# A change to a kernel

A Trainium2 kernel in Tile for eight cores. Each change is traced through the code before it is run; then its result is given, and at the end why.

## The inputs

From the reference program:

~~~python
D_MODEL = 1024
BATCH = 1
SEQ = 512
DEPTH = 1
ATTN_HEADS = 8
ATTN_HEAD_DIM = 64
ATTN_WIDTH = ATTN_HEADS * ATTN_HEAD_DIM
KV_LATENT = 128
IDX_HEADS = 8
IDX_HEAD_DIM = 64
TOPK_MAX = 256
Q_BLOCK = 128
POOL_WINDOWS = (2, 4, 8, 16)
POOL_GROUP = 128
POOL_WIDTH = len(POOL_WINDOWS) * POOL_GROUP
N_EXPERTS = 32
TOP_K_EXPERTS = 4
D_FF = 1024
SWIGLU_LIMIT = 7.0
SWIGLU_ALPHA = 1.702
MOE_BLOCK = 128
DEEPNORM_ALPHA = (2.0 * DEPTH) ** 0.25
DEEPNORM_BETA = (8.0 * DEPTH) ** -0.25
LN_EPS = 1e-5
N_MOD = 6
IN_SIZES = (ATTN_WIDTH, KV_LATENT, IDX_HEADS * IDX_HEAD_DIM, IDX_HEAD_DIM, IDX_HEADS, POOL_WIDTH, 2 * D_MODEL)
IN_COLS = sum(IN_SIZES)
kernel_name = 'hybrid_dsa_pool_moe_deepnorm_block'
_drawn_inputs = setup_float32
def setup_float32(seed: int = 0) -> dict:
    key = jax.random.key(0)
    ks = jax.random.split(key, 24)
    f32 = jnp.float32
    L, D, E, F, R = DEPTH, D_MODEL, N_EXPERTS, D_FF, KV_LATENT
    nrm = lambda k, shape, s: jax.random.normal(k, shape, f32) * s
    return {
        'x': nrm(ks[0], (BATCH, SEQ, D), 1.0),
        'c': nrm(ks[1], (BATCH, D), 1.0),
        'w_ada': nrm(ks[2], (L, D, N_MOD * D), 0.5 * D ** -0.5),
        'b_ada': nrm(ks[3], (L, N_MOD * D), 0.01),
        'w_in': nrm(ks[4], (L, D, IN_COLS), D ** -0.5),
        'kv_norm_g': 1.0 + nrm(ks[5], (L, R), 0.02),
        'w_uk': nrm(ks[6], (L, R, ATTN_HEADS, ATTN_HEAD_DIM), R ** -0.5),
        'w_uv': nrm(ks[7], (L, R, ATTN_HEADS, ATTN_HEAD_DIM), R ** -0.5),
        'w_pool_group': nrm(ks[8], (L, len(POOL_WINDOWS), POOL_GROUP, POOL_GROUP), POOL_GROUP ** -0.5),
        'pool_scale': 1.0 + nrm(ks[9], (L, POOL_WIDTH), 0.02),
        'w_branch_attn': nrm(ks[10], (L, ATTN_WIDTH, D), ATTN_WIDTH ** -0.5),
        'w_branch_pool': nrm(ks[11], (L, POOL_WIDTH, D), POOL_WIDTH ** -0.5),
        'w_out': nrm(ks[12], (L, D, D), D ** -0.5 * DEEPNORM_BETA),
        'ln1_g': 1.0 + nrm(ks[13], (L, D), 0.02),
        'ln1_b': nrm(ks[14], (L, D), 0.02),
        'w_router': nrm(ks[15], (L, D, E), D ** -0.5),
        'b_router': nrm(ks[16], (L, E), 0.01),
        'w_gate_up': nrm(ks[17], (L, E, D, 2 * F), D ** -0.5),
        'b_gate_up': nrm(ks[18], (L, E, 2 * F), 0.01),
        'w_down': nrm(ks[19], (L, E, F, D), F ** -0.5 * DEEPNORM_BETA),
        'b_down': nrm(ks[20], (L, E, D), 0.01),
        'ln2_g': 1.0 + nrm(ks[21], (L, D), 0.02),
        'ln2_b': nrm(ks[22], (L, D), 0.02),
    }
def setup_float32(seed=0):
    import zlib
    import numpy as np
    out = dict(_drawn_inputs(seed))
    spreads = {}
    factors = {'b_ada': 5.966,
     'kv_norm_g': 34.57,
     'pool_scale': 119.619,
     'b_router': 22.889,
     'b_gate_up': 55.741,
     'b_down': 39.512,
     'ln2_g': 21.023,
     'ln2_b': 21.408}
    for name, (base, spread) in spreads.items():
        noise = np.random.default_rng([zlib.crc32(name.encode()), seed]).standard_normal(out[name].shape)
        drawn = base * np.exp(spread * noise) if base else spread * noise
        out[name] = __import__('jax').numpy.asarray(drawn.astype(out[name].dtype))
    for name, factor in factors.items():
        out[name] = (out[name] * factor).astype(out[name].dtype)
    return out
def setup_inputs():
    return {k: jnp.asarray(v).astype(jnp.bfloat16) for k, v in setup_float32(0).items()}
~~~

## The kernel

This version passes the check below. Parts that the changes do not touch are left out, as marked.

~~~python
from concourse import mybir
import concourse.bass as bass
from concourse.dve_ops import TENSOR_ADD_SAT, TENSOR_MUL_SAT
BF = mybir.dt.bfloat16
F32 = mybir.dt.float32
I32 = mybir.dt.int32
ALU = mybir.AluOpType
ACTF = mybir.ActivationFunctionType
GROUPS = [list(range(8))]
ALPHA = 2.0 ** 0.25
EPS = 1e-5
NEG = -1.0e30
# ... lines 13 to 15 left out
def input_shard_spec():
    A = ("core_a", "core_b", "hbm")
    return {
        "w_ada": (None, None, A),
        "w_gate_up": (None, A, None, None),
        "b_gate_up": (None, A, None),
        "w_down": (None, A, None, None),
    }
def kernel(tc, ins, outs):
# ... lines 25 to 30 stand in the diff
        P0 = es.enter_context(tc.sbuf_pool(name="p0", bufs=1))
        PS = es.enter_context(tc.psum_pool(name="ps", bufs=8))
        SA = es.enter_context(tc.sbuf_pool(name="sa", bufs=1))
        WT = es.enter_context(tc.sbuf_pool(name="wt", bufs=1))
        def wt(shape, dt, name, off, bufs=1, tag=None):
            return WT.tile(shape, dt, name=name, tag=tag or name, bufs=bufs, offset=int(off * 1024))
        def ps(shape, dt=F32):
            return PS.tile(shape, dt, name="ps", tag="ps")
        def bc(ap, n):
            return ap.unsqueeze(2).broadcast_to([ap.shape[0], ap.shape[1], n])
        wgu = [None] * 4
        wdn = [None] * 4
        es1 = ExitStack()
        ST = es1.enter_context(tc.sbuf_pool(name="st", bufs=1))
        ET = mybir.EngineType
        wqi = wt([128, 8, 584], BF, "wqi", 0)
# ... lines 47 to 53 stand in the diff
        wada = wt([128, 8, 768], BF, "wada", 19.125)
        wuk = wt([128, 512], BF, "wuk", 79.125)
        wuv = wt([128, 512], BF, "wuv", 80.125)
        wpg = wt([128, 4, 128], BF, "wpg", 81.125)
        cv = P0.tile([8, 128], BF, name="cv")
        vpa = P0.tile([48, 128], BF, name="vpa")
        vp = P0.tile([40, 128], BF, name="vp")
# ... lines 61 to 67 stand in the diff
            d = SP.dma_start(out=out, in_=in_)
            if len(chain) >= depth:
                tc.add_manual_dep(d.ins, chain[-depth].ins.name, sync_dep, reason="bounds the DMA queue ahead of exchanges")
            if after is not None:
                tc.add_manual_dep(d.ins, after.ins.name, sync_dep, reason="keeps the queue free for an exchange")
            chain.append(d)
            return d
        win = ins["w_in"][0].rearrange("(k p) f -> p k f", p=128)
        wad = ins["w_ada"][0].rearrange("(k p) f -> p k f", p=128)
        xv = ins["x"][0].rearrange("(c p) f -> p c f", p=128)
        with tc.manual_schedule(engines={ET.PE, ET.DVE, ET.Activation, ET.Pool, ET.SP}):
            SP.dma_start(out=cv[:], in_=ins["c"][0].rearrange("(k p) -> k p", p=128))
            for h in range(4):
                load(wada[:, 2 * h:2 * h + 2, :], wad[:, 2 * h:2 * h + 2, :])
# ... lines 82 to 116 stand in the diff
            ident = P0.tile([128, 128], BF, name="ident")
            G.memset(ident[:], 0.0)
            G.affine_select(ident[:], ident[:], [[-1, 128]], ALU.not_equal, 1.0, base=0, channel_multiplier=1)
            mall = P0.tile([128, 8, 6], F32, name="mall")
            x1cm = tc.collective(replica_groups=GROUPS, shared_outs=[mall[:]], sems=1)
            x1c = x1cm.__enter__()
            psc = ps([128, 8], BF)
            T.transpose(psc[:], cv[:], ident[0:8, 0:8])
# ... lines 125 to 127 left out
            S.activation(ct[:], c32[:], ACTF.Tanh, scale=0.5)
            V.tensor_scalar(ct[:], ct[:], 1.0, 0.5, op0=ALU.add, op1=ALU.mult)
# ... lines 130 to 144 left out
            qib = ST.tile([128, 4, 2, 128], BF, name="qib")
            V.memset(qib[:], 0.0)
            qb = ST.tile([128, 4, 128], BF, name="qb", tag="qb")
            V.memset(qb[:], 0.0)
            cst = ST.tile([128, 960], BF, name="cst", tag="cst")
            V.memset(cst[:], 0.0)
            xT = ST.tile([128, 8, 528], BF, name="xT", tag="xT")
# ... lines 152 to 157 stand in the diff
                    T.matmul(pmod[:, m, :], wada[:, k, 128 * m:128 * m + 128], chl[:, k, :], start=k == 0, stop=k == 7)
# ... lines 159 to 165 stand in the diff
                G.affine_select(cst[64 * hf:64 * hf + 64, :], cst[64 * hf:64 * hf + 64, :], [[-1, 960]], ALU.is_ge, NEG, base=448, channel_multiplier=1)
            iot_i = ST.tile([128, CAP], I32, name="iot_i", tag="iot_i")
            G.iota(iot_i[:], [[1, CAP]], base=1, channel_multiplier=0)
            iot = P0.tile([128, CAP], F32, name="iot")
            G.tensor_copy(iot[:], iot_i[:])
            G.affine_select(tri[:], tri[:], [[1, 128]], ALU.is_gt, 0.0, base=0, channel_multiplier=-1)
            rci = ST.tile([128, 16], I32, name="rci")
            G.iota(rci[:], [[1, 16]], base=1, channel_multiplier=0)
            x1c.remote_dma_broadcast_einops(mall[:], mown[:], remote_sem=x1c.sems[0], repeat="R p f -> S p R f")
            kpi = ST.tile([33, 512], I32, name="kpi", tag="t3")
            kp = ST.tile([33, 512], BF, name="kp")
# ... lines 177 to 179 left out
            x1c.wait_inc(x1c.sems[0], 16, acquire=[mall[:]])
# ... lines 181 to 183 left out
            V.tensor_copy(hm[:], hms[:, bass.ds(pid, 1)])
            nhm = P0.tile([128, 1], F32, name="nhm")
            V.tensor_scalar(nhm[:], hm[:], -1.0, 1.0, op0=ALU.mult, op1=ALU.add)
            rcf = ST.tile([128, 16], F32, name="rcf")
            V.tensor_copy(rcf[:], rci[:])
            rc = ST.tile([128, 4, 64], F32, name="rc")
            rcd = ST.tile([128, 4, 16], F32, name="rcd")
# ... lines 191 to 193 left out
            for g, w in enumerate((2, 4, 8, 16)):
                V.tensor_scalar(rcd[:, g, :], rcd[:, g, :], nhm[:], float(w), op0=ALU.mult, op1=ALU.add)
            V.reciprocal(rc[:, :, 0:16], rcd[:])
            al = ST.tile([33, 4, 128], BF, name="al")
            for h in range(8):
                V.memset(al[:, h // 2, (h % 2) * 64:(h % 2) * 64 + 64], 2.0 ** -(h + 1))
            for k in range(8):
                pt = ps([128, 512], BF)
                for c in range(4):
                    T.transpose(pt[:, 128 * c:128 * c + 128], xr[:, c, 128 * k:128 * k + 128], ident[:])
                if k % 2:
                    V.tensor_copy(xT[:, k, 16:528], pt[:])
                else:
                    S.copy(xT[:, k, 16:528], pt[:])
            pva = ps([128, 48], BF)
# ... lines 209 to 216 stand in the diff
            V.tensor_scalar(sc1[:], mod[:, 8:16], 1.0, None, op0=ALU.add)
            sh1 = mod[:, 0:8]
            kw32 = SA.tile([128, 8, 64], F32, name="kw32", tag="kw32", offset=38912)
# ... lines 220 to 232 stand in the diff
            hh = ST.tile([128, 8, 80], BF, name="hh")
            S.copy(hh[:], h32[:])
            hl = ST.tile([128, 8, 64], BF, name="hl")
            V.tensor_tensor(hl[:], h32[:, :, 16:80], hh[:, :, 16:80], op=ALU.subtract)
            cw32 = SA.tile([128, 8, 128], F32, name="cw32", tag="cw32", offset=40960)
            G.tensor_tensor(cw32[:], wck[:], bc(sc1[:], 128), op=ALU.mult)
            cwh = SA.tile([128, 8, 128], BF, name="cwh", tag="cwh", offset=28672)
# ... lines 240 to 245 stand in the diff
            kb2 = P0.tile([64, 2], F32, name="kb2")
            V.tensor_copy(kb2[:], pkb[:])
            kb1 = P0.tile([64, 1], F32, name="kb1")
            V.tensor_tensor(kb1[:], kb2[:, 0:1], kb2[:, 1:2], op=ALU.add)
            pk = ps([128, 512])
            for i, w in enumerate((kwh, kwl)):
                for k in range(8):
                    T.matmul(pk[:], w[:, k].rearrange("p a b -> p (a b)"), xT[:, k, 16:528], start=(i == 0 and k == 0), stop=(i == 1 and k == 7))
            pkd = ps([128, 1])
# ... lines 255 to 262 stand in the diff
                    T.matmul(pq[:, g, :], wqi[:, k, 128 * g:128 + 128 * g], hh[:, k, 16:80], start=k == 0, stop=False)
                    T.matmul(pq[:, g, :], wqi[:, k, 128 * g:128 + 128 * g], hl[:, k, :], start=False, stop=k == 7)
            pw = ps([64, 8])
            for k in range(8):
                T.matmul(pw[:], hh[:, k, 16:80], wqi[:, k, 576:584], start=k == 0, stop=False)
                T.matmul(pw[:], hl[:, k, :], wqi[:, k, 576:584], start=False, stop=k == 7)
            kih = ST.tile([128, 512], BF, name="kih", tag="kih")
            V.tensor_scalar(kih[:], pk[:], kb[:], None, op0=ALU.add)
            kil = ST.tile([128, 512], BF, name="kil", tag="kil")
# ... lines 272 to 278 stand in the diff
            pw2 = ps([128, 8])
            T.matmul(pw2[:], ddt[0:64, :], wi64[:], start=True, stop=True)
            wi = P0.tile([128, 4], F32, name="wi")
            for hf in range(2):
                r = slice(64 * hf, 64 * hf + 64)
                S.copy(wi[r, :], pw2[r, :].rearrange("p (g t) -> p g t", t=2)[:, :, hf])
            acc = ST.tile([128, 512], F32, name="acc", tag="t4")
            for g in range(4):
                pd = ps([128, 512])
                T.matmul(pd[:], qib[:, g, 0, :], kih[:], start=True, stop=False)
                T.matmul(pd[:], qib[:, g, 1, :], kih[:], start=False, stop=False)
                T.matmul(pd[:], qib[:, g, 0, :], kil[:], start=False, stop=True)
                if g == 0:
                    V.tensor_scalar(acc[:], pd[:], 0.0, wi[:, 0:1], op0=ALU.max, op1=ALU.mult)
                else:
# ... lines 294 to 299 stand in the diff
            V.tensor_tensor(scr[:], psc2[:], cau[:], op=ALU.add)
# ... lines 301 to 307 stand in the diff
        mx = P0.tile([128, 8], F32, name="mx")
        selb = ST.tile([128, 512], BF, name="selb", tag="t1")
        for r in range(16):
            V.max(mx[:], scr[:])
            V.match_replace(scr[:], mx[:], scr[:], REPL)
        V.tensor_scalar(selb[:], scr[:], -2.0e38, NEG, op0=ALU.is_gt, op1=ALU.mult)
        pv = ps([128, 40], BF)
        T.transpose(pv[:, 0:NV], vp[0:NV, :], ident[0:NV, 0:NV])
        vT = P0.tile([128, 40], F32, name="vT")
        S.copy(vT[:, 0:NV], pv[:, 0:NV])
        def vcol(nm, n):
            return vT[:, vec[nm]:vec[nm] + n]
        shb = SA.tile([128, 8, 2, 128], BF, name="shb", tag="shb", offset=22016)
        G.tensor_copy(shb[:], shl[:].unsqueeze(3).broadcast_to([128, 8, 2, 128]))
        pc = ps([128, 4, 128])
        for c in range(4):
            for k in range(8):
                xc = xT[:, k, 16 + 128 * c:144 + 128 * c]
                T.matmul(pc[:, c, :], xc, cwh[:, k, :], start=k == 0, stop=False)
                T.matmul(pc[:, c, :], xc, cwl[:, k, :], start=False, stop=False)
# ... lines 328 to 333 stand in the diff
                T.matmul(pu[:, g, :], wu[:, k, 128 * g:128 * g + 128], hh[:, k, :], start=k == 0, stop=k == 7)
        csq = ST.tile([128, 4, 128], BF, name="csq", tag="t10")
        ssq = P0.tile([128, 4], F32, name="ssq")
        for c in range(4):
            S.activation(csq[:, c, :], pc[:, c, :], ACTF.Square, accum_out=ssq[:, c:c + 1])
        mhalf = P0.tile([128, 4], F32, name="mhalf")
        G.memset(mhalf[:], -0.5)
        G.tensor_scalar(ssq[:], ssq[:], 1.0 / 128.0, EPS, op0=ALU.mult, op1=ALU.add)
        G.tensor_tensor(ssq[:], ssq[:], mhalf[:], op=ALU.pow)
        u32 = ST.tile([128, 4, 80], F32, name="u32")
        S.copy(u32[:], pu[:])
        puk = ps([128, 512], BF)
        for g in range(4):
            T.transpose(puk[:, 128 * g:128 * g + 128], wuk[:, 128 * g:128 * g + 128], ident[:])
        pqq = ps([128, 4, 64])
        for g in range(4):
            for k in range(8):
                T.matmul(pqq[:, g, :], wq[:, k, 128 * g:128 * g + 128], hh[:, k, 16:80], start=k == 0, stop=k == 7)
        ck = ST.tile([128, 4, 128], BF, name="ck")
        for c in range(4):
            S.activation(ck[:, c, :], pc[:, c, :], ACTF.Copy, scale=ssq[:, c:c + 1])
        ukT = ST.tile([128, 512], BF, name="ukT", tag="kil")
        S.copy(ukT[:], puk[:])
        for hf in range(2):
            r = slice(64 * hf, 64 * hf + 64)
            S.copy(qb[r, :, r], pqq[r, :, :])
        pck = ps([128, 512], BF)
        for c in range(4):
            T.transpose(pck[:, 128 * c:128 * c + 128], ck[:, c, :], ident[:])
        pql = ps([128, 512])
        for g in range(4):
            T.matmul(pql[:, 128 * g:128 * g + 128], ukT[:, 128 * g:128 * g + 128], qb[:, g, :], start=True, stop=True)
        ckT = ST.tile([128, 512], BF, name="ckT")
# ... lines 367 to 372 stand in the diff
            cur = u32[:, g, :]
            n = 80
            st = 1
            while st < w:
                nx = ST.tile([128, 80], F32, name=f"pw{g}_{st}", tag=f"pw{st}")
                G.tensor_tensor(nx[:, 0:n - st], cur[:, st:n], cur[:, 0:n - st], op=ALU.add)
# ... lines 379 to 381 left out
            pm = ST.tile([128, 64], F32, name=f"pm{g}", tag="pm")
            G.tensor_tensor(pm[:], cur[:, n - 64:n], rc[:, g, :], op=ALU.mult)
            G.tensor_tensor(poo[:, g, :], pm[:], u32[:, g, 16:80], op=ALU.subtract)
        pls = []
        for g in range(4):
            pl = ps([128, 512])
            T.matmul(pl[:], ql[:, 128 * g:128 * g + 128], ckT[:], start=True, stop=False)
# ... lines 389 to 401 stand in the diff
        yp = ST.tile([128, 4, 64], BF, name="yp")
        for g in range(4):
            S.activation(yp[:, g, :], pyp[:, g, :], ACTF.Copy, scale=vcol("pool_scale", 4)[:, g:g + 1])
        sc2 = P0.tile([128, 8], F32, name="sc2")
        G.tensor_scalar(sc2[:], mod[:, 32:40], 1.0, None, op0=ALU.add)
# ... lines 407 to 409 left out
        G.tensor_tensor(hA[:], vcol("ln1_g", 8), sc2[:], op=ALU.mult)
        hB = P0.tile([128, 8], F32, name="hB")
        G.tensor_tensor(hB[:], vcol("ln1_b", 8), sc2[:], op=ALU.mult)
        G.tensor_tensor(hB[:], hB[:], mod[:, 24:32], op=ALU.add)
        axo = wt([128, 8, 64], F32, "axo", 31.125)
        G.tensor_scalar(axo[:], xo[:, :, 16:80], ALPHA, None, op0=ALU.mult)
        sm = P0.tile([128, 4], F32, name="sm")
        rs = P0.tile([128, 4], F32, name="rs")
        pp2 = ST.tile([128, 2, 4, 512], BF, name="pp2", tag="xT")
# ... lines 419 to 421 left out
        S.activation(dum[:], epst[:], ACTF.Exp)
        for g in range(4):
            T.matmul(pls[g][:], ident[:], selb[:], start=False, stop=True)
        for g in range(4):
            V.tensor_reduce(mxg[:, g:g + 1], pls[g][:], axis=mybir.AxisListType.X, op=ALU.max, negate=True)
            S.activation(pr[:, g, :], pls[g][:], ACTF.Exp, bias=mxg[:, g:g + 1], accum_out=sm[:, g:g + 1])
        pbp = ps([128, 8, 64])
        for j in range(8):
            for k in range(4):
                T.matmul(pbp[:, j, :], wbp[:, k, 128 * j:128 * j + 128], yp[:, k, :], start=k == 0, stop=k == 3)
# ... lines 432 to 437 stand in the diff
        T.transpose(pbt[:], bgu[:], ident[0:64, 0:64])
        bT = P0.tile([128, 4, 16], F32, name="bT")
        S.copy(bT[:].rearrange("p a b -> p (a b)"), pbt[:])
        G.tensor_scalar(bT[:, :, 8:16], bT[:, :, 8:16], 1.0, None, op0=ALU.add)
# ... lines 442 to 445 left out
        for g in range(4):
            for c in range(4):
                T.transpose(pps[c][:, 128 * g:128 * g + 128], pr[:, g, 128 * c:128 * c + 128], ident[:])
        for c in range(4):
            (V.tensor_copy if c % 2 else S.copy)(prT[:, c, :], pps[c][:])
        ol = ST.tile([128, 512], BF, name="ol", tag="t10")
        ya = ST.tile([128, 4, 64], BF, name="ya")
        for hf in range(2):
# ... lines 454 to 457 left out
            if hf:
                S.activation(ol[:, cs], pol[:], ACTF.Copy, scale=vcol("kv_norm_g", 1))
            else:
                V.tensor_scalar(ol[:, cs], pol[:], vcol("kv_norm_g", 1), None, op0=ALU.mult)
        for hf in range(2):
            pya = ps([128, 2, 128])
            for gg in range(2):
                g = 2 * hf + gg
                T.matmul(pya[:, gg, :], wuv[:, 128 * g:128 * g + 128], ol[:, 128 * g:128 * g + 128], start=True, stop=True)
            cp = S.copy if hf else V.tensor_copy
            cp(ya[0:64, 2 * hf:2 * hf + 2, :], pya[0:64, :, 0:64])
            cp(ya[64:128, 2 * hf:2 * hf + 2, :], pya[64:128, :, 64:128])
        S.activation(dum[:], epst[:], ACTF.Sqrt)
        ma = ST.tile([128, 8, 64], F32, name="ma", tag="t8")
        mix = wt([128, 8, 64], BF, "mix", 17.125)
        for hf in range(2):
            js = slice(4 * hf, 4 * hf + 4)
            pba = ps([128, 4, 64])
            for j in range(4 * hf, 4 * hf + 4):
                for k in range(4):
                    T.matmul(pba[:, j % 4, :], wba[:, k, 128 * j:128 * j + 128], ya[:, k, :], start=k == 0, stop=k == 3)
            V.scalar_tensor_tensor(ma[:, js, :], gt[:, js, :], 1.0, pba[:], op0=ALU.add, op1=ALU.mult)
            V.tensor_tensor(mix[:, js, :], ma[:, js, :], mp[:, js, :], op=ALU.add)
        es1.close()
        wo = wt([128, 8, 1024], BF, "wo", 0)
        wov = ins["w_out"][0].rearrange("(k p) f -> p k f", p=128)
        for h in range(4):
            load(wo[:, 2 * h:2 * h + 2, :], wov[:, 2 * h:2 * h + 2, :])
        def load_expert(e, a, b, after=None, part=slice(0, 12)):
            wgu[e], wdn[e] = a, b
            todo = []
            gv = ins["w_gate_up"][0, e].rearrange("(k p) f -> p k f", p=128)
            dv = ins["w_down"][0, e].rearrange("(k p) f -> p k f", p=128)
            for c in (0, 2, 1, 3):
                for h in range(2):
# ... lines 493 to 496 left out
            for o, i_ in todo[part]:
                load(o, i_, after=after)
                after = None
        load_expert(0, SA.tile([128, 8, 2048], BF, name="wguA", tag="wguA", offset=0), SA.tile([128, 8, 1024], BF, name="wdnA", tag="wdnA", offset=32768))
        load_expert(1, wt([128, 8, 2048], BF, "wguC", 35.125), wt([128, 8, 1024], BF, "wdnC", 67.125), part=slice(0, 6))
        SB = es.enter_context(tc.sbuf_pool(name="sb", bufs=1, reuse_waits="tile"))
        def warm(n):
            pdm = ps([128, 512])
            for i in range(n):
                T.matmul(pdm[:], ident[:], hot, start=True, stop=True)
        def layernorm_T(psum_half, gain, base, zz, zs, out, then=None):
            pst = ps([128, 128])
            halves = [psum_half(0), psum_half(1)]
            for hf in range(2):
                js = slice(4 * hf, 4 * hf + 4)
                if gain is None:
                    V.tensor_tensor(zz[:, js, :], halves[hf], base[:, js, :], op=ALU.add)
                else:
                    V.tensor_tensor(zz[:, js, :], halves[hf], bc(gain[:, js], 64), op=ALU.mult)
                    V.tensor_tensor(zz[:, js, :], zz[:, js, :], base[:, js, :], op=ALU.add)
                S.copy(zs[:, js, 0, :], zz[:, js, :])
# ... lines 518 to 525 left out
            V.tensor_scalar(vr[:], vr[:], 0.0, EPS, op0=ALU.max, op1=ALU.add)
            S.activation(vr[:], vr[:], ACTF.Sqrt)
            V.tensor_tensor(out, zz[:], st[:, 0, :].unsqueeze(1).broadcast_to([128, 8, 64]), op=ALU.subtract)
            V.reciprocal(vr[:], vr[:])
            for hf in range(2):
                js = slice(4 * hf, 4 * hf + 4)
                V.tensor_tensor(out[:, js, :], out[:, js, :], vr[:].unsqueeze(1).broadcast_to([128, 4, 64]), op=ALU.mult)
# ... lines 533 to 540 left out
        hot = ones[:].unsqueeze(1).broadcast_to([128, 4, 128])
        zz = wt([128, 8, 64], F32, "zz", 19.125)
        zs = wt([128, 8, 2, 64], BF, "zs", 21.125)
        nT = wt([128, 8, 64], F32, "nT", 23.125)
        h2 = wt([128, 8, 64], F32, "h2", 25.125)
        h2b = wt([128, 8, 64], BF, "h2b", 27.125)
        h2l = wt([128, 8, 64], BF, "h2l", 30.125)
        h2o = wt([64, 1024], BF, "h2o", 28.125)
        def to_h2(hf):
            for kk in range(2):
                k = 4 * hf + kk
                S.activation(h2[:, k, :], nT[:, k, :], ACTF.Identity, scale=hA[:, k:k + 1], bias=hB[:, k:k + 1])
                k += 2
                V.tensor_scalar(h2[:, k, :], nT[:, k, :], hA[:, k:k + 1], hB[:, k:k + 1], op0=ALU.mult, op1=ALU.add)
            S.copy(h2b[:, 4 * hf:4 * hf + 2, :], h2[:, 4 * hf:4 * hf + 2, :])
# ... lines 556 to 558 left out
        for hf in range(2):
            ph = ps([64, 512], BF)
            for k in range(4):
                T.transpose(ph[:, 128 * k:128 * k + 128], h2b[:, 4 * hf + k, :], ident[:])
            (S.copy if hf else V.tensor_copy)(h2o[:, 512 * hf:512 * hf + 512], ph[:])
        x2c.remote_dma_broadcast_einops(hall[:], h2o[:], remote_sem=x2c.sems[0], repeat="R (c i) d -> S (R i) c d", sizes={"c": 4, "i": 16})
        S.activation(dum[:], epst[:], ACTF.Exp)
        V.tensor_tensor(h2l[:], h2[:], h2b[:], op=ALU.subtract)
        prt = ps([64, 32])
        for k in range(8):
            T.matmul(prt[:], h2b[:, k, :], wr[:, k, :], start=k == 0, stop=False)
        for k in range(8):
            T.matmul(prt[:], h2l[:, k, :], wr[:, k, :], start=False, stop=k == 7)
        warm(4)
        lgt = P0.tile([64, 32], F32, name="lgt")
        V.tensor_tensor(lgt[:], prt[:], brb[:], op=ALU.add)
# ... lines 575 to 582 left out
        S.activation(ex[:], lgt[:], ACTF.Exp, bias=nm1[:])
        V.scalar_tensor_tensor(ex[:], lw[:], -2.0e38, ex[:], op0=ALU.is_lt, op1=ALU.mult)
        sg = P0.tile([64, 1], F32, name="sg")
        V.tensor_reduce(sg[:], ex[:], axis=mybir.AxisListType.X, op=ALU.add)
# ... lines 587 to 589 left out
        x2c.remote_dma_broadcast_einops(gall[:], go[:], remote_sem=x2c.sems[1], repeat="R (c i) d -> S (R i) c d", sizes={"c": 4, "i": 16})
        pgt_ = ps([32, 64], BF)
        T.transpose(pgt_[:], go[:], ident[0:64, 0:64])
        goT = P0.tile([32, 64], BF, name="goT")
        goi = S.copy(goT[:], pgt_[:])
# ... lines 595 to 601 stand in the diff
        S.copy(bs[:], pbd[:])
        G.tensor_tensor(bs[:], bs[:], bc(mod[:, 40:48], 64), op=ALU.mult)
        G.tensor_tensor(x1[:], nT[:], bc(vcol("ln1_g", 8), 64), op=ALU.mult)
        G.tensor_tensor(x1[:], x1[:], bc(vcol("ln1_b", 8), 64), op=ALU.add)
        G.tensor_scalar(x1[:], x1[:], ALPHA, None, op0=ALU.mult)
        G.tensor_tensor(bs[:], bs[:], x1[:], op=ALU.add)
        x2c.wait_inc(x2c.sems[1], 16, acquire=[gall[:]])
        x2c.wait_inc(x2c.sems[0], 16, acquire=[hall[:]])
        x2cm.__exit__(None, None, None)
        mk = P0.tile([128, 4, 4], BF, name="mk")
        gown = gall[:, :, bass.ds(pid * 4, 4)]
# ... lines 613 to 615 left out
        load_expert(2, SB.tile([128, 8, 2048], BF, name="wguB", tag="wguB", offset=0), SB.tile([128, 8, 1024], BF, name="wdnB", tag="wdnB", offset=32768), after=gowi)
# ... lines 617 to 621 left out
        V.scalar_tensor_tensor(pos[:], ppos[:], 1.0, mk[:], op0=ALU.add, op1=ALU.mult)
        mo_off = [0.0]
        mo_tags = {}
        def mo(shape, dt, name, tag=None, bufs=1):
# ... lines 626 to 635 left out
            return wt(shape, dt, name, mo_tags[tag], bufs=bufs, tag=tag)
# ... lines 637 to 656 left out
        def gather(e, sel):
            tr, vr, ar = T.shape_register(e), V.shape_register(e), S.shape_register(e)
            xe = mo([128, 8, STEP], BF, f"xe{e}", tag="xe", bufs=2)
            for q in range(4):
                px = ps([128, 2, STEP])
                for kk in range(2):
                    k = 2 * q + kk
                    for c in range(4):
# ... lines 665 to 667 left out
                        T.matmul(o, hall[:, c, 128 * k:128 * k + 128], i_, start=c == 0, stop=c == 3)
# ... lines 669 to 671 left out
                else:
                    S.activation(o.shape_from_register(ar), i_.shape_from_register(ar), ACTF.Copy) if e else S.copy(o, i_)
            return xe
        def swi_in(e, q, pgt, pln):
            g_, s_, l_ = [mo([128, 2, STEP], BF, f"{nm}{e}_{q}", tag=nm + "_", bufs=2) for nm in "gsl"]
            vr, vb, ar = V.shape_register(e), V.shape_register(4 + e), S.shape_register(e)
            for dst, src, col, hi, lo in ((g_, pgt, 2 * q, 7.0, -MULBIG), (l_, pln, 8 + 2 * q, 8.0, -6.0)):
                b = bT[:, e, col:col + 2].unsqueeze(2).broadcast_to([128, 2, CAP])
                V.custom_op(TENSOR_ADD_SAT, out=dst[:, :, 0:CAP].shape_from_register(vr), in0=src[:, :, 0:CAP].shape_from_register(vr), in1=b.shape_from_register(vb), s0=hi, s1=lo)
                if dst is g_:
                    S.activation(s_[:, :, 0:CAP].shape_from_register(ar), g_[:, :, 0:CAP].shape_from_register(ar), ACTF.Sigmoid, scale=1.702)
# ... lines 683 to 705 left out
        def down(e, act):
            tr, vr, v8, ar, a4 = T.shape_register(e), V.shape_register(e), V.shape_register(8 + e), S.shape_register(e), S.shape_register(8 + e)
            for q in range(4):
# ... lines 709 to 713 left out
                o, i_ = yE[q // 2][:, 2 * (q % 2):2 * (q % 2) + 2, :], py[:, :, 0:CAP]
                if q % 2:
                    V.tensor_copy(o.shape_from_register(v8), i_.shape_from_register(vr))
                    dv = slice(0, CAP) if e == 0 else bass.ds(vbase[e - 1], CAP)
# ... lines 718 to 728 left out
        def sel_t(sg_, b, selT):
            pt = ps([128, 512], BF)
            for c in range(4):
                T.transpose(pt[:, 128 * c:128 * c + 128], sg_[:, c, 128 * b:128 * b + 128], ident[:])
            o, i_ = selT.rearrange("p (r c i) -> p c r i", r=8, c=4), pt[:].rearrange("p (c r i) -> p c r i", c=4, r=8)
            (V.tensor_copy if b % 2 else S.copy)(o, i_)
        def y_t(b, hf):
            pty = ps([128, 512], BF)
            for jj in range(4):
                i_ = yT[hf][:, jj, 128 * b:128 * b + 128]
                if b:
                    T.matmul(pty[:, 128 * jj:128 * jj + 128].shape_from_register(T.shape_register(8 + b)), i_, ident[:].shape_from_register(T.shape_register(8 + b)), is_transpose=True)
                else:
                    T.transpose(pty[:, 128 * jj:128 * jj + 128], i_, ident[:])
# ... lines 743 to 746 left out
            else:
                r = S.shape_register(12 + b)
                S.activation(o.shape_from_register(r), i_.shape_from_register(r), ACTF.Copy) if b else S.copy(o, i_)
        def scatter(k, dst):
# ... lines 751 to 760 left out
            else:
                S.activation(o, i_, ACTF.Copy, scale=g2[:, k:k + 1])
# ... lines 763 to 765 left out
        def slow_block(e, base, wg_, wd_, yacc):
            sel = sb([128, 4, CAP], BF, f"sel{e}_{base}", tag="sel")
            sg_ = sb([128, 4, 128], BF, f"selg{e}_{base}", tag="selg")
            for c in range(4):
                V.tensor_scalar(sel[:, c, 0:128], iot[:, 0:128], float(base), pos[:, c, e:e + 1], op0=ALU.add, op1=ALU.is_equal)
# ... lines 771 to 773 left out
            for k in range(8):
                px = ps([128, 128])
                for c in range(4):
                    T.matmul(px[:], hall[:, c, 128 * k:128 * k + 128], sel[:, c, 0:128], start=c == 0, stop=c == 3)
                S.copy(xe[:, k, 0:128], px[:])
            for j in range(8):
# ... lines 780 to 787 left out
                V.tensor_scalar(g_, pgt[:], bT[:, e, j:j + 1], 7.0, op0=ALU.add, op1=ALU.min)
                S.activation(s_, g_, ACTF.Sigmoid, scale=1.702)
                V.tensor_scalar(l_, pln[:], bT[:, e, 8 + j:9 + j], 8.0, op0=ALU.add, op1=ALU.min)
# ... lines 791 to 793 left out
            for hf in range(2):
# ... lines 795 to 797 left out
                S.copy(y[:, 512 * hf:512 * hf + 512], py[:])
            selT = sb([128, 512], BF, f"selT{e}_{base}", tag="selT0")
            sel_t(sg_, 0, selT[:])
            for k in range(8):
                pyf = ps([128, 512])
                T.matmul(pyf[:], ident[:], yacc[:, k, :], start=True, stop=False)
                T.matmul(pyf[:], y[:, 128 * k:128 * k + 128], selT[:], start=False, stop=True)
                S.copy(yacc[:, k, :], pyf[:])
        if True:
# ... lines 807 to 829 left out
            for e in range(1, 4):
                V.tensor_tensor(bsf[:, e:e + 1], bsf[:, e - 1:e], cnf[:, e:e + 1], op=ALU.add)
# ... lines 832 to 834 left out
            V.tensor_scalar(nbf[:], nbf[:], 1.0, None, op0=ALU.add)
# ... lines 836 to 842 left out
            sg = gated_select()
            act0 = gate_up(0, xe0)
            act1 = gate_up(1, xe1)
            xe2 = gather(2, sel)
            sel = one_hot(3)
# ... lines 848 to 854 stand in the diff
            xe3 = gather(3, sel)
            down(1, act1)
            ysrc = wt([128, 2, 8, 4, 64], BF, "ysrc", 35.125)
            yrcv = wt([128, 2, 8, 256], BF, "yrcv", 35.125 + 8)
            x3cm = tc.collective(replica_groups=GROUPS, shared_outs=[yrcv[:]], sems=2)
# ... lines 860 to 875 left out
            S.activation(dum[:], epst[:], ACTF.Sqrt)
# ... lines 877 to 881 left out
            for hf in range(2):
                x3c.remote_dma_broadcast_einops(yrcv[:, hf], ysrc[:, hf].rearrange("p r k t -> p (r k t)"), remote_sem=x3c.sems[hf], rearrange="R p (S f) -> S p R f", sizes={"S": 8})
            for hf in range(2):
                x3c.wait_inc(x3c.sems[hf], 16, acquire=[yrcv[:, hf]])
            x3cm.__exit__(None, None, None)
            def pys_half(hf):
                p = ps([128, 4, 64])
                for r in range(8):
                    T.matmul(p[:].rearrange("p a b -> p (a b)"), ident[:], yrcv[:, hf, r, :], start=r == 0, stop=r == 7)
                return p[:]
            z2 = wt([128, 8, 64], F32, "z2", 35.125 + 16)
            def tail(sfx, halves, base):
                oall = [wt([128, 4, 512], BF, f"oall{hf}{sfx}", 35.125 + 32 + 4 * hf, tag=f"oall{hf}") for hf in range(2)]
                x4cm = tc.collective(replica_groups=GROUPS, shared_outs=[oall[0][:], oall[1][:]], sems=2)
                x4c = x4cm.__enter__()
                zs2 = wt([128, 8, 2, 64], BF, "zs2" + sfx, 35.125 + 19, tag="zs2")
                n2 = wt([128, 8, 64], F32, "n2" + sfx, 35.125 + 21, tag="n2")
                o2 = wt([128, 8, 64], BF, "o2" + sfx, 35.125 + 24, tag="o2")
                lg2, lb2 = vcol("ln2_g", 8), vcol("ln2_b", 8)
                oo = [wt([64, 512], BF, f"oo{hf}{sfx}", 35.125 + 25 + hf, tag=f"oo{hf}") for hf in range(2)]
                def affine(hf):
                    for kk in (0, 2, 1, 3):
                        k = 4 * hf + kk
                        o, i_ = o2[:, k, :].rearrange("p (c i) -> p i c", c=4), n2[:, k, :].rearrange("p (i c) -> p i c", c=4)
                        if kk < 2:
                            S.activation(o, i_, ACTF.Identity, scale=lg2[:, k:k + 1], bias=lb2[:, k:k + 1])
                        else:
                            V.tensor_scalar(o, i_, lg2[:, k:k + 1], lb2[:, k:k + 1], op0=ALU.mult, op1=ALU.add)
                layernorm_T(halves, None, base, z2, zs2, n2[:], affine)
                for hf in range(2):
                    po = ps([64, 512], BF)
                    for k in range(4):
                        T.transpose(po[:, 128 * k:128 * k + 128], o2[:, 4 * hf + k, :], ident[:])
                    (S.copy if hf else V.tensor_copy)(oo[hf][:], po[:])
                    x4c.remote_dma_broadcast_einops(oall[hf][:], oo[hf][:], remote_sem=x4c.sems[hf], repeat="R (c i) d -> S (R i) c d", sizes={"c": 4, "i": 16})
                ov = outs[0][0].rearrange("(p c) d -> p c d", c=4)
                for hf in range(2):
                    x4c.wait_inc(x4c.sems[hf], 16, acquire=[oall[hf][:]])
                x4cm.__exit__(None, None, None)
                for hf in range(2):
                    SP.dma_start(out=ov[:, :, 512 * hf:512 * hf + 512], in_=oall[hf][:])
            tail("", pys_half, bs)
            mka = P0.tile([128, 4, 32], BF, name="mka")
            V.tensor_scalar(mka[:], gall[:], 0.0, None, op0=ALU.is_gt)
# ... lines 926 to 934 left out
            with tc.If(cmx[0] > CAP):
                yacc = wt([128, 8, 512], BF, "yacc", 35.125 + 36)
                G.memset(yacc[:], 0.0)
                for e in range(4):
                    with tc.If(cnt[e] > CAP):
                        wg_ = SA.tile([128, 8, 2048], BF, name=f"wguS{e}", tag="wguA", offset=0)
                        wd_ = SA.tile([128, 8, 1024], BF, name=f"wdnS{e}", tag="wdnA", offset=32768)
                        SP.dma_start(out=wg_[:], in_=ins["w_gate_up"][0, e].rearrange("(k p) f -> p k f", p=128))
                        SP.dma_start(out=wd_[:], in_=ins["w_down"][0, e].rearrange("(k p) f -> p k f", p=128))
# ... lines 944 to 951 left out
                with tc.collective(replica_groups=GROUPS, shared_outs=[yrl[:]], sems=1) as x5c:
                    x5c.remote_dma_broadcast_einops(yrl[:], ysl[:].rearrange("p r k t -> p (r k t)"), remote_sem=x5c.sems[0], rearrange="R p (S f) -> S p R f", sizes={"S": 8})
                    x5c.wait_inc(x5c.sems[0], 16, acquire=[yrl[:]])
                pex = ps([128, 8, 64])
                for r in range(8):
                    T.matmul(pex[:].rearrange("p a b -> p (a b)"), ident[:], yrl[:, r, :], start=r == 0, stop=r == 7)
                ex2 = SB.tile([128, 8, 64], F32, name="ex2", tag="ex2", offset=1024 * 36)
                V.tensor_tensor(ex2[:], pex[:], bc(g2, 64), op=ALU.mult)
                tail("s", lambda hf: ex2[:, 4 * hf:4 * hf + 4, :], z2)
        t1b.__exit__(None, None, None)
~~~

## The check

Each version is built for the chip and then run in the instruction-level simulator with its race detector on. The run must end, and the outputs must be finite and agree with the reference within bounds. A version can fail by a data race, a semaphore race, a deadlock, NaN or inf, wrong values, a read of memory that it has not written, or a refusal by the build. The simulator fills memory that was never written with NaN and refuses most reads of bytes that still belong to an earlier tile. Tile gives a tile its slot at its first write; tiles of one tag take their slots in the order in which the code first writes them, while other ready work may be reordered; a deadlock over slots is found when the kernel is built.

## Change 1, to the kernel above

~~~diff
--- before.py
+++ after.py
@@ -25,6 +25,7 @@
     nc = tc.nc
     V, S, G, T, SP = nc.vector, nc.scalar, nc.gpsimd, nc.tensor, nc.sync
     pid = V.partition_id()
+    spid = SP.partition_id()
     from contextlib import ExitStack
     es = ExitStack()
     with es:
@@ -47,7 +48,9 @@
         wck = wt([128, 8, 128], BF, "wck", 9.125)
         wq = wt([128, 8, 512], BF, "wq", 11.125)
         wu = wt([128, 8, 512], BF, "wu", 39.125)
-        wg = wt([128, 8, 2048], BF, "wg", 47.125)
+        wgp = wt([128, 8, 256], BF, "wgp", 47.125)
+        wgs = wt([128, 8, 256], BF, "wgs", 51.125)
+        gts = wt([128, 8, 2, 64], BF, "gts", 55.125)
         wba = wt([128, 4, 1024], BF, "wba", 19.125)
         wbp = wt([128, 4, 1024], BF, "wbp", 27.125)
         xr = wt([128, 4, 1024], BF, "xr", 31.125)
@@ -61,7 +64,7 @@
         brb = P0.tile([64, 32], BF, name="brb")
         wr = P0.tile([128, 8, 32], BF, name="wr")
         bgu = P0.tile([64, 128], BF, name="bgu")
-        bdn = P0.tile([32, 1024], BF, name="bdn")
+        bdn = [wt([32, 512], BF, f"bdn{i}", 16.125 + 2 * i) for i in range(2)]
         sync_dep = mybir.DependencyInfo(mybir.DependencyClass.Sync, mybir.DependencyReason.DATA)
         chain = []
         def load(out, in_, depth=3, after=None):
@@ -82,35 +85,6 @@
             S.dma_start(out=vpa[:], in_=ins["b_ada"][0].rearrange("(k p) -> k p", p=128))
             for h in range(2):
                 load(xr[:, 2 * h:2 * h + 2, :], xv[:, 2 * h:2 * h + 2, :])
-            for h in range(2):
-                load(wqi[:, 4 * h:4 * h + 4, :], win[:, 4 * h:4 * h + 4, 640:1224])
-            load(wck[:], win[:, :, 512:640])
-            r0 = 0
-            vec = {}
-            for nm, n in (("ln1_g", 8), ("ln1_b", 8), ("ln2_g", 8), ("ln2_b", 8), ("pool_scale", 4), ("kv_norm_g", 1)):
-                SP.dma_start(out=vp[r0:r0 + n, :], in_=ins[nm][0].rearrange("(k p) -> k p", p=128))
-                vec[nm] = r0
-                r0 += n
-            NV = r0
-            for h in range(2):
-                load(wq[:, 4 * h:4 * h + 4, :], win[:, 4 * h:4 * h + 4, 0:512])
-            load(wuk[:], ins["w_uk"][0].rearrange("r h d -> r (h d)"))
-            for h in range(2):
-                load(wu[:, 4 * h:4 * h + 4, :], win[:, 4 * h:4 * h + 4, 1224:1736])
-            load(wpg[:], ins["w_pool_group"][0].rearrange("g c d -> c g d"))
-            load(wuv[:], ins["w_uv"][0].rearrange("r h d -> r (h d)"))
-            for h in range(8):
-                load(wg[:, h, :], win[:, h, 1736:3784])
-            wbav = ins["w_branch_attn"][0].rearrange("(k p) f -> p k f", p=128)
-            wbpv = ins["w_branch_pool"][0].rearrange("(k p) f -> p k f", p=128)
-            for h in range(2):
-                load(wbp[:, 2 * h:2 * h + 2, :], wbpv[:, 2 * h:2 * h + 2, :])
-            for h in range(2):
-                load(wba[:, 2 * h:2 * h + 2, :], wbav[:, 2 * h:2 * h + 2, :])
-            SP.dma_start(out=brb[:], in_=ins["b_router"][0].partition_broadcast(64))
-            SP.dma_start(out=wr[:], in_=ins["w_router"][0].rearrange("(k p) f -> p k f", p=128))
-            SP.dma_start(out=bgu[:], in_=ins["b_gate_up"][0].rearrange("e (c p) -> (e c) p", p=128))
-            SP.dma_start(out=bdn[:], in_=ins["b_down"][0])
             dum = P0.tile([128, 1], F32, name="dum")
             V.memset(dum[:], 0.0)
             S.activation(dum[:], dum[:], ACTF.Tanh)
@@ -152,6 +126,11 @@
             V.memset(xT[:, :, 0:16], 0.0)
             tri = P0.tile([128, 128], BF, name="tri")
             V.memset(tri[:], 1.0)
+            def warm0(n):
+                pdm = ps([128, 512])
+                for i in range(n):
+                    T.matmul(pdm[:], ident[:], ident[:].unsqueeze(1).broadcast_to([128, 4, 128]), start=True, stop=True)
+            warm0(11)
             pmod = ps([128, 6, 2])
             for m in range(6):
                 for k in range(8):
@@ -159,7 +138,36 @@
             mown = P0.tile([128, 6], F32, name="mown")
             mtmp = P0.tile([128, 6, 2], F32, name="mtmp")
             V.tensor_copy(mtmp[:], pmod[:])
-            V.tensor_tensor(mown[:], mtmp[:, :, 0], mtmp[:, :, 1], op=ALU.add)
+            mown_i = V.tensor_tensor(mown[:], mtmp[:, :, 0], mtmp[:, :, 1], op=ALU.add)
+            for h in range(2):
+                load(wqi[:, 4 * h:4 * h + 4, :], win[:, 4 * h:4 * h + 4, 640:1224], after=None if h else mown_i)
+            load(wck[:], win[:, :, 512:640])
+            r0 = 0
+            vec = {}
+            for nm, n in (("ln1_g", 8), ("ln1_b", 8), ("ln2_g", 8), ("ln2_b", 8), ("pool_scale", 4), ("kv_norm_g", 1)):
+                SP.dma_start(out=vp[r0:r0 + n, :], in_=ins[nm][0].rearrange("(k p) -> k p", p=128))
+                vec[nm] = r0
+                r0 += n
+            NV = r0
+            load(wgp[:], win[:, :, bass.ds(spid * 256 + 1736, 256)])
+            for h in range(2):
+                load(wq[:, 4 * h:4 * h + 4, :], win[:, 4 * h:4 * h + 4, 0:512])
+            load(wuk[:], ins["w_uk"][0].rearrange("r h d -> r (h d)"))
+            for h in range(2):
+                load(wu[:, 4 * h:4 * h + 4, :], win[:, 4 * h:4 * h + 4, 1224:1736])
+            load(wpg[:], ins["w_pool_group"][0].rearrange("g c d -> c g d"))
+            load(wuv[:], ins["w_uv"][0].rearrange("r h d -> r (h d)"))
+            wbav = ins["w_branch_attn"][0].rearrange("(k p) f -> p k f", p=128)
+            wbpv = ins["w_branch_pool"][0].rearrange("(k p) f -> p k f", p=128)
+            for h in range(2):
+                load(wbp[:, 2 * h:2 * h + 2, :], wbpv[:, 2 * h:2 * h + 2, :])
+            for h in range(2):
+                load(wba[:, 2 * h:2 * h + 2, :], wbav[:, 2 * h:2 * h + 2, :])
+            SP.dma_start(out=brb[:], in_=ins["b_router"][0].partition_broadcast(64))
+            SP.dma_start(out=wr[:], in_=ins["w_router"][0].rearrange("(k p) f -> p k f", p=128))
+            SP.dma_start(out=bgu[:], in_=ins["b_gate_up"][0].rearrange("e (c p) -> (e c) p", p=128))
+            for i in range(2):
+                SP.dma_start(out=bdn[i][:], in_=ins["b_down"][0][:, 512 * i:512 * i + 512])
             for b in (0, 64, -64):
                 G.affine_select(ddt[:], ddt[:], [[-1, 128]], ALU.not_equal, 1.0, base=b, channel_multiplier=1)
             for hf in range(2):
@@ -209,8 +217,6 @@
             T.transpose(pva[:], vpa[:], ident[0:48, 0:48])
             bada = P0.tile([128, 48], F32, name="bada")
             V.tensor_copy(bada[:], pva[:])
-            xo = ST.tile([128, 8, 80], BF, name="xo")
-            V.tensor_copy(xo[:], xT[:, :, bass.ds(pid * 64, 80)])
             mod = P0.tile([128, 48], F32, name="mod")
             V.tensor_tensor(mod[:], mall[:].rearrange("p r f -> p (r f)"), bada[:], op=ALU.add)
             sc1 = P0.tile([128, 8], F32, name="sc1")
@@ -220,13 +226,15 @@
             V.tensor_tensor(kw32[:], wqi[:, :, 512:576], bc(sc1[:], 64), op=ALU.mult)
             kwh = SA.tile([128, 8, 2, 64], BF, name="kwh", tag="kwh", offset=34816)
             kwl = SA.tile([128, 8, 2, 64], BF, name="kwl", tag="kwl", offset=36864)
-            for d in range(2):
-                S.copy(kwh[:, :, d, :], kw32[:])
+            S.copy(kwh[:, :, 0, :], kw32[:])
+            V.tensor_copy(kwh[:, :, 1, :], kw32[:])
             shl = P0.tile([128, 8, 2], BF, name="shl")
             V.tensor_copy(shl[:, :, 0], sh1)
             V.tensor_tensor(shl[:, :, 1], sh1, shl[:, :, 0], op=ALU.subtract)
             V.tensor_tensor(kwl[:, :, 0, :], kw32[:], kwh[:, :, 0, :], op=ALU.subtract)
             V.tensor_copy(kwl[:, :, 1, :], kwl[:, :, 0, :])
+            xo = ST.tile([128, 8, 80], BF, name="xo")
+            V.tensor_copy(xo[:], xT[:, :, bass.ds(pid * 64, 80)])
             h32 = SA.tile([128, 8, 80], F32, name="h32", tag="h32", offset=26112)
             V.tensor_tensor(h32[:], xo[:], bc(sc1[:], 80), op=ALU.mult)
             V.tensor_tensor(h32[:], h32[:], bc(sh1, 80), op=ALU.add)
@@ -240,6 +248,8 @@
             cwl = SA.tile([128, 8, 128], BF, name="cwl", tag="cwl", offset=30720)
             S.copy(cwh[:], cw32[:])
             G.tensor_tensor(cwl[:], cw32[:], cwh[:], op=ALU.subtract)
+            G.tensor_tensor(wgs[:], wgp[:], bc(sc1[:], 256), op=ALU.mult)
+            warm0(5)
             pkb = ps([64, 2])
             for k in range(8):
                 T.matmul(pkb[:], wqi[:, k, 512:576], shl[:, k, :], start=k == 0, stop=k == 7)
@@ -255,8 +265,6 @@
             T.matmul(pkd[:], ddt[0:64, :], kb1[:], start=True, stop=True)
             kb = P0.tile([128, 1], F32, name="kb")
             V.tensor_copy(kb[:], pkd[:])
-            cau = ST.tile([128, 512], BF, name="cau")
-            V.tensor_copy(cau[:], cst[:, bass.ds(448 - pid * 64, 512)])
             pq = ps([128, 4, 64])
             for g in range(4):
                 for k in range(8):
@@ -272,7 +280,7 @@
             V.scalar_tensor_tensor(kil[:], pk[:], kb[:], kih[:], op0=ALU.add, op1=ALU.subtract)
             for hf in range(2):
                 r = slice(64 * hf, 64 * hf + 64)
-                V.tensor_copy(qib[r, :, 0, r], pq[r, :, :])
+                S.copy(qib[r, :, 0, r], pq[r, :, :])
                 V.tensor_tensor(qib[r, :, 1, r], pq[r, :, :], qib[r, :, 0, r], op=ALU.subtract)
             wi64 = P0.tile([64, 8], F32, name="wi64")
             S.copy(wi64[:], pw[:])
@@ -294,6 +302,8 @@
                     rl = ST.tile([128, 512], F32, name="rl", tag="rl", bufs=2)
                     S.activation(rl[:], pd[:], ACTF.Relu)
                     V.scalar_tensor_tensor(acc[:], rl[:], wi[:, g:g + 1], acc[:], op0=ALU.mult, op1=ALU.add)
+            cau = ST.tile([128, 512], BF, name="cau")
+            V.tensor_copy(cau[:], cst[:, bass.ds(448 - pid * 64, 512)])
             psc2 = ps([128, 512])
             T.matmul(psc2[:], ddt[:], acc[:], start=True, stop=True)
             scr = ST.tile([128, 512], F32, name="scr", tag="t5")
@@ -301,7 +311,8 @@
         tc.no_sync_barrier()
         hall = P0.tile([128, 4, 1024], BF, name="hall")
         gall = P0.tile([128, 4, 32], BF, name="gall")
-        x2cm = tc.collective(replica_groups=GROUPS, shared_outs=[hall[:], gall[:]], sems=2)
+        gt = P0.tile([128, 16, 64], BF, name="gt")
+        x2cm = tc.collective(replica_groups=GROUPS, shared_outs=[hall[:], gall[:], gt[:]], sems=3)
         x2c = x2cm.__enter__()
         t1b = tc.manual_schedule(engines={ET.PE, ET.DVE, ET.Activation, ET.Pool})
         t1b.__enter__()
@@ -328,6 +339,19 @@
             for k in range(8):
                 for i in range(2):
                     T.matmul(pc[:, c, :], shb[:, k, i, :], wck[:, k, :], start=False, stop=k == 7 and i == 1)
+        pgb = ps([128, 2, 2])
+        for c in range(2):
+            for k in range(8):
+                T.matmul(pgb[:, c, :], wgp[:, k, 128 * c:128 * c + 128], shl[:, k, :], start=k == 0, stop=k == 7)
+        gb2 = P0.tile([128, 2, 2], F32, name="gb2")
+        S.activation(gb2[:], pgb[:], ACTF.Copy, scale=0.5)
+        gbh = P0.tile([128, 2], F32, name="gbh")
+        G.tensor_tensor(gbh[:], gb2[:, :, 0], gb2[:, :, 1], op=ALU.add)
+        for c in range(2):
+            pg = ps([128, 512])
+            for k in range(8):
+                T.matmul(pg[:], wgs[:, k, 128 * c:128 * c + 128], xT[:, k, 16:528], start=k == 0, stop=k == 7)
+            S.activation(gts[:, :, c, :], pg[:].rearrange("p (r t) -> p r t", r=8), ACTF.Tanh, scale=0.5, bias=gbh[:, c:c + 1])
         pu = ps([128, 4, 80])
         for g in range(4):
             for k in range(8):
@@ -367,6 +391,7 @@
         S.activation(ckT[:], pck[:], ACTF.Copy, scale=vcol("kv_norm_g", 1))
         ql = ST.tile([128, 512], BF, name="ql", tag="kih")
         S.activation(ql[:], pql[:], ACTF.Copy, scale=0.125)
+        x2c.remote_dma_broadcast_einops(gt[:].rearrange("p (r c) t -> p r (c t)", r=8), gts[:].rearrange("p r c t -> p (r c t)"), remote_sem=x2c.sems[2], rearrange="R p (S f) -> S p R f", sizes={"S": 8})
         G.tensor_scalar(u32[:, :, 0:16], u32[:, :, 0:16], hm[:], None, op0=ALU.mult)
         poo = ST.tile([128, 4, 64], BF, name="poo")
         for g, w in enumerate((2, 4, 8, 16)):
@@ -389,13 +414,6 @@
             T.matmul(pl[:], al[:, g, :], kp[:], start=False, stop=False)
             T.matmul(pl[:], ident[:], cau[:], start=False, stop=False)
             pls.append(pl)
-        gt = ST.tile([128, 16, 64], BF, name="gt", tag="cst")
-        for hf in range(2):
-            pg = ps([128, 8, 64])
-            for j in range(8):
-                for k in range(8):
-                    T.matmul(pg[:, j, :], wg[:, k, 1024 * hf + 128 * j:1024 * hf + 128 * j + 128], hh[:, k, 16:80], start=k == 0, stop=k == 7)
-            S.activation(gt[:, 8 * hf:8 * hf + 8, :], pg[:], ACTF.Tanh, scale=0.5)
         pyp = ps([128, 4, 64])
         for g in range(4):
             T.matmul(pyp[:, g, :], wpg[:, g, :], poo[:, g, :], start=True, stop=True)
@@ -432,6 +450,7 @@
         mp = ST.tile([128, 8, 64], F32, name="mp", tag="t7")
         bp = ST.tile([128, 8, 64], F32, name="bp", tag="t8")
         S.copy(bp[:], pbp[:])
+        x2c.wait_inc(x2c.sems[2], 16, acquire=[gt[:]])
         G.tensor_tensor(mp[:], gt[:, 8:16, :], bp[:], op=ALU.mult)
         G.tensor_tensor(mp[:], mp[:], bp[:], op=ALU.add)
         pbt = ps([128, 64], BF)
@@ -595,7 +614,7 @@
         load_expert(1, wgu[1], wdn[1], after=goi, part=slice(6, 12))
         pbd = ps([128, 8, 64])
         for j in range(8):
-            T.matmul(pbd[:, j, :], bdn[:, 128 * j:128 * j + 128], goT[:], start=True, stop=True)
+            T.matmul(pbd[:, j, :], bdn[j // 4][:, 128 * (j % 4):128 * (j % 4) + 128], goT[:], start=True, stop=True)
         warm(4)
         x1 = wt([128, 8, 64], F32, "x1", 33.125)
         bs = P0.tile([128, 8, 64], F32, name="bs")
@@ -848,7 +867,7 @@
             _, vbase = nc.values_load_multi_w_load_instructions(bsi[0:1, 0:3], engines=[ET.DVE], min_val=1, max_val=3 * CAP, skip_runtime_bounds_check_because="sums of clamped counts")
             yE = [wt([128, 4, CAP], BF, f"yE{hf}", 35.125 + 16 + 1.5 * hf) for hf in range(2)]
             for hf in range(2):
-                G.memset(yE[hf][:], 0.0)
+                V.memset(yE[hf][:], 0.0)
             down(0, act0)
             load_expert(3, SA.tile([128, 8, 2048], BF, name="wguA2", tag="wguA", offset=0), SA.tile([128, 8, 1024], BF, name="wdnA2", tag="wdnA", offset=32768))
             act2 = gate_up(2, xe2)
~~~

### Trace

1. The diff in order:
   - `spid = SP.partition_id()` is added.
   - `wg` (32 KiB at 47.125) becomes `wgp` (4 KiB at 47.125), `wgs` (4 KiB at 51.125) and `gts` (2 KiB at 55.125).
   - `bdn` leaves P0 for two WT tiles of 1 KiB at 16.125 and 18.125.
   - The weight loads move after `mown_i`. The `wg` loads become one `wgp` load at columns `spid * 256 + 1736`, and `bdn` loads in halves.
   - `warm0` is added, called with 11 and 5 matmuls on tag `ps`.
   - `xo` and `cau` move later. One `kwh` copy goes to V, and the `qib` copy goes to S.
   - `wgs` is computed on G.
   - `gt` moves from ST tag `cst` to P0 and becomes a third shared output of x2, with `sems=3`.
   - The gate is computed per column shard (`pgb`, `gb2`, `gbh`, two `pg`), sent by `x2c.sems[2]`, and waited for before `mp`. The old gate matmuls go.
   - `pbd` reads the `bdn` halves, and the `yE` memset goes from G to V.

2. Column arithmetic of the shard. IN_SIZES puts the gate at 512+128+512+64+8+512 = 1736, and it is 2048 wide. Core 0 takes 1736 to 1992, core 3 takes 2504 to 2760, and core 7 takes 3528 to 3784, which is exactly IN_COLS. The load destination is [128, 8, 256] and the source has the same shape. The register belongs to SP and the DMA is issued on SP, so the value sits on the issuing engine.

3. Does the new gate equal the old one? The old value was tanh(0.5 · W^T h), with h = x(1+sc) + sh. The new weights are `wgs` = W·`sc1`, and `sc1` is 1 + `mod[:, 8:16]`. `pg` is wgs^T x over `xT[:, k, 16:528]`. The bias is 0.5 of W^T(sh_hi + sh_lo), since `shl` holds the two parts of `sh1` and `gbh` adds the two scaled columns. The activation computes func(scale·in + bias), so 0.5·pg + gbh is the right argument. Rounding moves from bf16 `hh` to bf16 `wgs`, which is of the same size.

4. Layout of the exchange. `pg` columns are 8 × 64 tokens, written to `gts[:, r, c, :]`. Source row p flattened is (S, f) with f = (c, t) = 128, and S runs over 8 destinations. The destination `gt` viewed as `p r (c t)` receives sender R in row R. Feature 256R + 128c + p therefore lands at index 2R + c: R=0, c=0 gives 0, R=3, c=1 gives 7, and R=7, c=1 gives 15. The old index j of `gt[:, j, :]` was feature 128j + p, so 128·7 + p = 256·3 + 128 + p agrees. The readers split at 0:8 and 8:16 as before.

5. Is `gt` read before arrival? The first printed reader is `G.tensor_tensor(mp[:], gt[:, 8:16, :], ...)`, directly after `x2c.wait_inc(x2c.sems[2], 16, acquire=[gt[:]])`. V reads `gt[:, js, :]` for `ma` later in the code. The tile dependency on the acquire covers that read. Index 2 needs `sems=3`, which the collective has. The x1 and x3 exchanges also reach 16 for one broadcast, and sems 0, 1 and 2 each carry one broadcast and one wait, so no increment is shared.

6. PSUM. `pgb` is 16 bytes per partition, and each `pg` is 2048, one bank. The two groups of `pgb` share a bank, but c=0 ends at k=7 before c=1 starts, so the second start clears bits of a finished sum only. Slots: `pc` stays live until `ck`, then `pgb`, `pg`, `pg`, `pu`, `puk` and `pqq` follow, seven with `pc`. `pgb` and `pg` are evacuated on S by the first activations after `pc` is made, so `pck` and `pql` find free slots. `warm0` tiles have no reader and free after their last matmul; `ident` is written by Pool before them.

7. Operand legality. `wgs` and `gbh` on G read SBUF only (`wgp`, `sc1`, `gb2`). `gb2` is the SBUF copy of `pgb` made by S, so Pool never touches PSUM. The new `qib` copy on S reads PSUM and writes SBUF, and V then subtracts across engines under a tile dependency. The `yE` memset on V is to SBUF.

8. Can the later loads block the early chain? `mown` needs `pmod`, hence `wada`, `chl` and `ident`. The `wada` and `c` loads are printed ahead of the wait on `mown_i`, as are the `xr` and `vpa` loads. `wqi` is needed only by `kw32` and later. No cycle arises. `load` uses `chain[-3]`, whose members are issued earlier.

9. Bytes of `bdn`. `wq` covers 11.125 to 19.125. `bdn[0]` covers 16.125 to 17.125 and `bdn[1]` 18.125 to 19.125. `mix` covers 17.125 to 18.125 between them, `wo` ends at 16, and `zz` starts at 19.125. The halves thus overlap `wq` only, among the printed tiles up to `pbd`. The read at j=0 is `bdn[0][:, 0:128]`, at j=3 `bdn[0][:, 384:512]`, at j=4 `bdn[1][:, 0:128]`, and at j=7 `bdn[1][:, 384:512]`.

10. Does the `bdn` load deadlock? It needs `wq` released, and the last readers of `wq` are the `pqq` matmuls. These are written later, after `tc.no_sync_barrier()`. Overlap with later-written readers occurs already: `wbp` and `wba` load over `wada` and `xr` before some of their readers are written, but those readers lie in the same block. `pqq` needs `wq` and `hh`, neither of which depends on `bdn`, and the `bdn` loads are the last SP instructions of the block, so at run time SP merely waits. Later SP loads such as `wo` need `wq` free too. Whether the barrier forbids placing `pqq` before `bdn` at build time is not printed. If it binds all engines, the build would find a deadlock; if it binds each queue, SP and PE are independent. The data dependencies alone hold no cycle.

11. Later reuse of `gts`, `wgp` and `wgs`. `wguC` at 35.125 to 67.125 covers all three, so its load waits for their readers, including the local end of the exchange. The exchange does not depend on `wguC`. P0 loses 2 KiB for `bdn` and gains 2 KiB for `gt` plus a few bytes.

12. Moved reads. `xo` is written before `h32` reads it. `cau` is written before the `pls` matmuls, and `cst` is no longer reused by `gt`, so the later read of `cst` is safe.

13. Weighing: the arithmetic, exchange, semaphores and PSUM order all close. The riskiest new access is the `bdn` load over `wq` across the barrier. Its run-time order closes because the `pqq` matmuls need nothing from it; a build-time slot deadlock stays possible. The forecast is a pass, with that doubt.

Verdict before the run: it passes the check (chance of passing: 57 in 100).

### Result

The version deadlocked.

~~~text
concourse.bass_interp.DeadlockException: Deadlock detected!
Tile bdn0_133 (needed by I-278, InstDMACopy from kernel.py::170) is waiting for a slot of tag 'bdn0' (without tag= or offset=, a tile's tag is its name) of pool 'wt' (bufs=1); live tiles on the bytes of that tag's free slots: wq_115.
If tiles on the same bytes must be live at the same time, give one of them other bytes, for example with offset= or a larger ring window.
Core 0, ins I-279, InstDMACopy from kernel.py::170 deadlocked waiting for instruction I-278, InstDMACopy from kernel.py::170 to start in instruction I-279
Core 0, ins I-594, InstTileBarrier from kernel.py::311 deadlocked waiting for instruction I-278, InstDMACopy from kernel.py::170 to start in instruction I-594
Core 0, ins I-594, InstTileBarrier from kernel.py::311 deadlocked waiting for instruction I-279, InstDMACopy from kernel.py::170 to start in instruction I-594
Core 0, ins I-598, InstRemoteDMABroadcastHostgenTriggerAnt from kernel.py::316 deadlocked waiting for instruction I-594, InstTileBarrier from kernel.py::311 to start in instruction I-598
Core 0, ins I-599, InstRegisterAlu from kernel.py::316 deadlocked waiting for instruction I-594, InstTileBarrier from kernel.py::311 to start in instruction I-599
Core 0, ins I-601, InstTileManualSchedule from kernel.py::317 deadlocked waiting for instruction I-594, InstTileBarrier from kernel.py::311 to start in instruction I-601
Core 0, ins I-604, InstMax from kernel.py::322 deadlocked waiting for instruction I-594, InstTileBarrier from kernel.py::311 to start in instruction I-604
Core 0, ins I-605, InstMatchReplace from kernel.py::323 deadlocked waiting for instruction I-604, InstMax from kernel.py::322 to complete in instruction I-605
Core 0, ins I-605, InstMatchReplace from kernel.py::323 deadlocked waiting for instruction I-594, InstTileBarrier from kernel.py::311 to start in instruction I-605
Core 0, ins I-606, InstMax from kernel.py::322 deadlocked waiting for instructi
~~~

## Trying a fix

Step 10 left this possibility open. I-278 is the `bdn[0]` load, whose slot lies on live `wq_115`; I-594 is the barrier, which waits for I-278 and I-279 to start. The `pqq` reads that free `wq` stand behind it, so the loads must follow them.

~~~diff
--- before.py
+++ after.py
@@ -167,6 +167,4 @@
             SP.dma_start(out=wr[:], in_=ins["w_router"][0].rearrange("(k p) f -> p k f", p=128))
             SP.dma_start(out=bgu[:], in_=ins["b_gate_up"][0].rearrange("e (c p) -> (e c) p", p=128))
-            for i in range(2):
-                SP.dma_start(out=bdn[i][:], in_=ins["b_down"][0][:, 512 * i:512 * i + 512])
             for b in (0, 64, -64):
                 G.affine_select(ddt[:], ddt[:], [[-1, 128]], ALU.not_equal, 1.0, base=b, channel_multiplier=1)
@@ -503,4 +501,6 @@
         for h in range(4):
             load(wo[:, 2 * h:2 * h + 2, :], wov[:, 2 * h:2 * h + 2, :])
+        for i in range(2):
+            SP.dma_start(out=bdn[i][:], in_=ins["b_down"][0][:, 512 * i:512 * i + 512])
         def load_expert(e, a, b, after=None, part=slice(0, 12)):
             wgu[e], wdn[e] = a, b
~~~

Both `bdn` first writes now come after the `pqq` matmuls and before `pbd`, so the barrier no longer holds back the release of `wq`. The halves keep their bytes beside `wo`, `mix` and `zz`, and no space total changes. The remaining risks are a tile in a left-out line on those bytes and a second fault behind the deadlock, in the new gate exchange or the reuse of its bytes by `wguC`. A pass is more likely than not. Chance of passing: 71 in 100.

The patched version passed the check.

The pass confirms that the first writes of `bdn`, placed after the `pqq` matmuls, can get their slots, and that no second fault fails the check; the patched version was not run on a chip. The patch cures the fault and adds no explicit dependency; beyond the wait that the shared bytes need, the loads only take a later place in SP's queue. It gives up only the early place of two loads, which now follow those of `wo`. The smaller gate shard and its exchange stay.

## Why change 1 failed

The deciding rule is the check's own: a tile gets its slot at its first write, and a deadlock over slots is found when the kernel is built. The message adds that the barrier waits for both `bdn` loads, written before it, to start, and that instructions written after it wait for the barrier. A slot freed only by readers behind that barrier therefore comes too late. Before the change `bdn` had its own bytes in P0, so its load needed nothing from `wq`.

On a chip. The build stops while the instructions are being ordered, so no program exists and nothing reaches a chip.

The trace in hindsight. Step 10 found the place and both outcomes and left the choice open; step 13 gave the wrong one the greater weight. The sentences of step 10 "at run time SP merely waits" and "The data dependencies alone hold no cycle" look at data and queues only. The slot wait is met while the kernel is built, and there the barrier is one of the edges.

Step 10 rightly set the case of `wbp` and `wba` apart. `wbp` (27.125 to 35.125) and `wba` (19.125 to 27.125) cover `wada` and the first half of `xr`, whose printed readers, the `pmod` matmuls and the `pt` transposes, all stand before the barrier.

Step 5 rightly rested on the acquire of `wait_inc`: the call holds no engine, and this core's later reads and writes of `gt` wait for the count. The patched version keeps the gate exchange and passed.

To carry over. When a tile is moved onto another tile's bytes, look for readers of the old tile that are written after the new tile's first write. Each of them must be able to go ahead without that write: a reader that waits for it, directly or through other instructions, makes a deadlock, and a `no_sync_barrier()` between the two is such a wait. A later-written reader that waits for nothing of the kind does no harm, as the `pt` transposes of `xr` show.
